# Rewrite of the row-wise ReLU-and-sum kernel: larger input chunks in three buffers, a ScalarE-to-VectorE pipeline for most chunks, and a tapered tail

A Trainium2 kernel in raw Bass, reviewed for correctness before it was run.

## The reference

~~~python
import numpy as np
def setup_inputs():
    batch, seq, dim = 32, 512, 1024
    return {
        "x": np.random.randn(batch, seq, dim).astype(np.float32),
    }
def reference(x: np.ndarray) -> np.ndarray:
    relu_x = np.maximum(x, 0)
    return np.sum(relu_x, axis=-1).astype(np.float32)
import numpy as _np_drawn
_drawn = setup_inputs
def setup_inputs():
    _np_drawn.random.seed(29391719)
    return _drawn()
~~~

## The kernel before

This version passed the check below.

~~~python
from contextlib import ExitStack
import concourse.bass as bass
from concourse import mybir
P = 128
CHUNKS = [8] * 15 + [4, 2, 1, 1]
NB = 4
def kernel_body(
    nc: bass.Bass,
    x: bass.AP,
    out: bass.AP,
):
    fp32 = mybir.dt.float32
    ALU = mybir.AluOpType
    AF = mybir.ActivationFunctionType
    B, S, D = x.shape
    rows = B * S
    J = rows // P
    chunks = list(CHUNKS)
    assert sum(chunks) == J
    CHMAX = max(chunks)
    nchunks = len(chunks)
    assert nchunks >= NB
    xv = x.rearrange("b s d -> (b s) d").rearrange("(p j) d -> p j d", p=P)
    ov = out.rearrange("b s -> (b s)").rearrange("(p j) -> p j", p=P)
    def split_rows(nr):
        ndve = (nr * 52 + 51) // 100
        return ndve, nr - ndve
    with ExitStack() as ctx:
        buf = ctx.enter_context(nc.sbuf_tensor("buf", [P, NB, CHMAX, D], fp32))
        res = ctx.enter_context(nc.sbuf_tensor("res", [P, J], fp32))
        sem_in = [ctx.enter_context(nc.semaphore(f"sem_in{i}")) for i in range(NB)]
        sem_v = [ctx.enter_context(nc.semaphore(f"sem_v{i}")) for i in range(NB)]
        sem_a = [ctx.enter_context(nc.semaphore(f"sem_a{i}")) for i in range(NB)]
        sem_out = ctx.enter_context(nc.semaphore("sem_out"))
        block = ctx.enter_context(nc.Block("main_block"))
        fills = [0] * NB
        v_done = [0] * NB
        a_done = [0] * NB
        last_v = None
        last_a = None
        plan = []
        joff = 0
        for nr in chunks:
            b = fills[0] * 0 + (len(plan) % NB)
            k = fills[b]
            fills[b] += 1
            ndve, nact = split_rows(nr)
            d = dict(
                nr=nr,
                b=b,
                k=k,
                j=joff,
                ndve=ndve,
                nact=nact,
                wait_v=v_done[b],
                wait_a=a_done[b],
            )
            if ndve > 0:
                v_done[b] += 1
                last_v = (b, v_done[b])
            if nact > 0:
                a_done[b] += 1
                last_a = (b, a_done[b])
            plan.append(d)
            joff += nr
        @block.sync
        def _(eng):
            for p_ in plan:
                b, k, nr, j = p_["b"], p_["k"], p_["nr"], p_["j"]
                if k > 0:
                    if p_["wait_v"] > 0:
                        eng.wait_ge(sem_v[b], p_["wait_v"])
                    if p_["wait_a"] > 0:
                        eng.wait_ge(sem_a[b], p_["wait_a"])
                eng.dma_start(
                    out=buf[:, b, :nr, :], in_=xv[:, j : j + nr, :]
                ).then_inc(sem_in[b], 16)
            assert last_v is not None and last_a is not None
            eng.wait_ge(sem_v[last_v[0]], last_v[1])
            eng.wait_ge(sem_a[last_a[0]], last_a[1])
            eng.dma_start(out=ov[:, :], in_=res[:, :]).then_inc(sem_out, 16)
            eng.wait_ge(sem_out, 16)
        @block.vector
        def _(vec):
            for p_ in plan:
                b, k, nr, j, ndve = p_["b"], p_["k"], p_["nr"], p_["j"], p_["ndve"]
                if ndve == 0:
                    continue
                vec.wait_ge(sem_in[b], 16 * (k + 1))
                ins = None
                for r in range(ndve):
                    ins = vec.tensor_scalar(
                        out=buf[:, b, r, :],
                        in0=buf[:, b, r, :],
                        scalar1=0.0,
                        scalar2=None,
                        op0=ALU.max,
                        op1=ALU.add,
                        accum_out=res[:, j + r : j + r + 1],
                    )
                ins.then_inc(sem_v[b], 1)
        @block.scalar
        def _(act):
            for p_ in plan:
                b, k, nr, j, ndve, nact = (
                    p_["b"],
                    p_["k"],
                    p_["nr"],
                    p_["j"],
                    p_["ndve"],
                    p_["nact"],
                )
                if nact == 0:
                    continue
                act.wait_ge(sem_in[b], 16 * (k + 1))
                ins = None
                for r in range(ndve, nr):
                    ins = act.activation(
                        buf[:, b, r, :],
                        buf[:, b, r, :],
                        AF.Relu,
                        accum_out=res[:, j + r : j + r + 1],
                    )
                ins.then_inc(sem_a[b], 1)
_INS = ['x']
_OUTS = [((32, 512), 'float32')]
def kernel(**inputs):
    import numpy as _np
    import concourse.bacc as _bacc
    from concourse import mybir as _mybir
    from concourse.bass_utils import run_bass_kernel_spmd as _run
    nc = _bacc.Bacc("TRN2", target_bir_lowering=False, num_devices=1)
    arrays, args = {}, []
    for name in _INS:
        a = _np.ascontiguousarray(inputs[name])
        if a.dtype.kind in "iu":
            a = a.astype(_np.int64)
        arrays[f"in_{name}_dram"] = a
        args.append(nc.dram_tensor(f"in_{name}_dram", a.shape, _mybir.dt.from_np(a.dtype), kind="ExternalInput").ap())
    for i, (shape, dtype) in enumerate(_OUTS):
        dt = _mybir.dt.from_np(_np.dtype(dtype))
        args.append(nc.dram_tensor(f"out_{i}_dram", shape, dt, kind="ExternalOutput").ap())
    kernel_body(nc, *args)
    r = _run(nc, [arrays], core_ids=[0])
    got = tuple(r.results[0][f"out_{i}_dram"] for i in range(len(_OUTS)))
    return got[0]
~~~

## The change

The kernel loads x in seven chunks of 16 rows per partition through three SBUF buffers, then a tail of 8, 4, 2 and 1 rows and a last row in two halves. For the first six chunks ScalarE applies ReLU in place in steps of 2, 6 and 8 rows, and VectorE sums each step with one `tensor_reduce`. The seventh chunk and the tail alternate rows between the engines with fused ReLU and accumulation. The first half of the last row is summed into an extra column beside the second half, so one more pass gives the complete sum.

~~~diff
--- before.py
+++ after.py
@@ -1,128 +1,107 @@
-from contextlib import ExitStack
 import concourse.bass as bass
 from concourse import mybir
 P = 128
-CHUNKS = [8] * 15 + [4, 2, 1, 1]
-NB = 4
+D = 1024
+BIG = 16
+NBIG = 7
+NTWO = 6
+NB = 3
+STEPS = [2, 6, 8]
+TAIL = [8, 4, 2, 1]
+LAST = [512, 512]
 def kernel_body(
     nc: bass.Bass,
     x: bass.AP,
     out: bass.AP,
 ):
     fp32 = mybir.dt.float32
     ALU = mybir.AluOpType
     AF = mybir.ActivationFunctionType
-    B, S, D = x.shape
-    rows = B * S
-    J = rows // P
-    chunks = list(CHUNKS)
-    assert sum(chunks) == J
-    CHMAX = max(chunks)
-    nchunks = len(chunks)
-    assert nchunks >= NB
+    X = mybir.AxisListType.X
+    B, S, _ = x.shape
+    J = B * S // P
+    assert BIG * NBIG + sum(TAIL) + 1 == J and sum(LAST) == D
     xv = x.rearrange("b s d -> (b s) d").rearrange("(p j) d -> p j d", p=P)
     ov = out.rearrange("b s -> (b s)").rearrange("(p j) -> p j", p=P)
-    def split_rows(nr):
-        ndve = (nr * 52 + 51) // 100
-        return ndve, nr - ndve
-    with ExitStack() as ctx:
-        buf = ctx.enter_context(nc.sbuf_tensor("buf", [P, NB, CHMAX, D], fp32))
-        res = ctx.enter_context(nc.sbuf_tensor("res", [P, J], fp32))
-        sem_in = [ctx.enter_context(nc.semaphore(f"sem_in{i}")) for i in range(NB)]
-        sem_v = [ctx.enter_context(nc.semaphore(f"sem_v{i}")) for i in range(NB)]
-        sem_a = [ctx.enter_context(nc.semaphore(f"sem_a{i}")) for i in range(NB)]
-        sem_out = ctx.enter_context(nc.semaphore("sem_out"))
-        block = ctx.enter_context(nc.Block("main_block"))
-        fills = [0] * NB
-        v_done = [0] * NB
-        a_done = [0] * NB
-        last_v = None
-        last_a = None
-        plan = []
-        joff = 0
-        for nr in chunks:
-            b = fills[0] * 0 + (len(plan) % NB)
-            k = fills[b]
-            fills[b] += 1
-            ndve, nact = split_rows(nr)
-            d = dict(
-                nr=nr,
-                b=b,
-                k=k,
-                j=joff,
-                ndve=ndve,
-                nact=nact,
-                wait_v=v_done[b],
-                wait_a=a_done[b],
-            )
-            if ndve > 0:
-                v_done[b] += 1
-                last_v = (b, v_done[b])
-            if nact > 0:
-                a_done[b] += 1
-                last_a = (b, a_done[b])
-            plan.append(d)
-            joff += nr
-        @block.sync
-        def _(eng):
-            for p_ in plan:
-                b, k, nr, j = p_["b"], p_["k"], p_["nr"], p_["j"]
-                if k > 0:
-                    if p_["wait_v"] > 0:
-                        eng.wait_ge(sem_v[b], p_["wait_v"])
-                    if p_["wait_a"] > 0:
-                        eng.wait_ge(sem_a[b], p_["wait_a"])
-                eng.dma_start(
-                    out=buf[:, b, :nr, :], in_=xv[:, j : j + nr, :]
-                ).then_inc(sem_in[b], 16)
-            assert last_v is not None and last_a is not None
-            eng.wait_ge(sem_v[last_v[0]], last_v[1])
-            eng.wait_ge(sem_a[last_a[0]], last_a[1])
-            eng.dma_start(out=ov[:, :], in_=res[:, :]).then_inc(sem_out, 16)
-            eng.wait_ge(sem_out, 16)
-        @block.vector
-        def _(vec):
-            for p_ in plan:
-                b, k, nr, j, ndve = p_["b"], p_["k"], p_["nr"], p_["j"], p_["ndve"]
-                if ndve == 0:
-                    continue
-                vec.wait_ge(sem_in[b], 16 * (k + 1))
-                ins = None
-                for r in range(ndve):
-                    ins = vec.tensor_scalar(
-                        out=buf[:, b, r, :],
-                        in0=buf[:, b, r, :],
-                        scalar1=0.0,
-                        scalar2=None,
-                        op0=ALU.max,
-                        op1=ALU.add,
-                        accum_out=res[:, j + r : j + r + 1],
-                    )
-                ins.then_inc(sem_v[b], 1)
-        @block.scalar
-        def _(act):
-            for p_ in plan:
-                b, k, nr, j, ndve, nact = (
-                    p_["b"],
-                    p_["k"],
-                    p_["nr"],
-                    p_["j"],
-                    p_["ndve"],
-                    p_["nact"],
-                )
-                if nact == 0:
-                    continue
-                act.wait_ge(sem_in[b], 16 * (k + 1))
-                ins = None
-                for r in range(ndve, nr):
-                    ins = act.activation(
-                        buf[:, b, r, :],
-                        buf[:, b, r, :],
-                        AF.Relu,
-                        accum_out=res[:, j + r : j + r + 1],
-                    )
-                ins.then_inc(sem_a[b], 1)
+    buf = nc.alloc_sbuf_tensor("buf", [P, NB, BIG, D], fp32)
+    last = nc.alloc_sbuf_tensor("last", [P, LAST[1] + 1], fp32)
+    res = nc.alloc_sbuf_tensor("res", [P, J], fp32)
+    n_in = NBIG + len(TAIL) + 2
+    s_in = [nc.alloc_semaphore(f"s_in{i}") for i in range(n_in)]
+    s_act = nc.alloc_semaphore("s_act")
+    s_dve = nc.alloc_semaphore("s_dve")
+    s_part = nc.alloc_semaphore("s_part")
+    s_tact = nc.alloc_semaphore("s_tact")
+    s_tdve = nc.alloc_semaphore("s_tdve")
+    s_out = nc.alloc_semaphore("s_out")
+    sp, act, dve = nc.sync, nc.scalar, nc.vector
+    tb = NBIG % NB
+    for c in range(NBIG + 1):
+        if c >= NB:
+            sp.wait_ge(s_dve, len(STEPS) * (c - NB + 1))
+        if c < NBIG:
+            sp.dma_start(
+                out=buf[:, c % NB, :, :], in_=xv[:, c * BIG : (c + 1) * BIG, :]
+            ).then_inc(s_in[c], 16)
+    r = 0
+    tail = []
+    for i, n in enumerate(TAIL):
+        sp.dma_start(
+            out=buf[:, tb, r : r + n, :],
+            in_=xv[:, NBIG * BIG + r : NBIG * BIG + r + n, :],
+        ).then_inc(s_in[NBIG + i], 16)
+        tail.append((r, n, s_in[NBIG + i]))
+        r += n
+    sp.dma_start(
+        out=buf[:, tb, r, 0 : LAST[0]], in_=xv[:, J - 1, 0 : LAST[0]]
+    ).then_inc(s_in[-2], 16)
+    sp.dma_start(out=last[:, 0 : LAST[1]], in_=xv[:, J - 1, LAST[0] : D]).then_inc(
+        s_in[-1], 16
+    )
+    for c in range(NTWO):
+        b, r = c % NB, 0
+        act.wait_ge(s_in[c], 16)
+        for i, n in enumerate(STEPS):
+            t = buf[:, b, r : r + n, :]
+            act.activation(t, t, AF.Relu).then_inc(s_act, 1)
+            dve.wait_ge(s_act, len(STEPS) * c + i + 1)
+            dve.tensor_reduce(
+                out=res[:, c * BIG + r : c * BIG + r + n], in_=t, axis=X, op=ALU.add
+            ).then_inc(s_dve, 1)
+            r += n
+    def on_act(t, acc):
+        return act.activation(t, t, AF.Relu, accum_out=acc)
+    def on_dve(t, acc):
+        return dve.tensor_scalar(
+            out=t, in0=t, scalar1=0.0, scalar2=None, op0=ALU.max, op1=ALU.add, accum_out=acc
+        )
+    j0 = NBIG * BIG
+    for c in range(NTWO, NBIG):
+        act.wait_ge(s_in[c], 16)
+        dve.wait_ge(s_in[c], 16)
+        for i in range(BIG):
+            f = on_act if i % 2 else on_dve
+            f(buf[:, c % NB, i, :], res[:, c * BIG + i : c * BIG + i + 1])
+    for r, n, s in tail:
+        act.wait_ge(s, 16)
+        if n > 1:
+            dve.wait_ge(s, 16)
+        for i in range(r, r + n):
+            f = on_act if n == 1 or (i - r) % 2 else on_dve
+            ins = f(buf[:, tb, i, :], res[:, j0 + i : j0 + i + 1])
+            if f is on_act:
+                last_act = ins
+    last_act.then_inc(s_tact, 1)
+    dve.wait_ge(s_in[-2], 16)
+    on_dve(buf[:, tb, BIG - 1, 0 : LAST[0]], last[:, LAST[1] : LAST[1] + 1]).then_inc(s_part, 1)
+    dve.wait_ge(s_part, 1)
+    dve.wait_ge(s_in[-1], 16)
+    on_dve(last[:, :], res[:, J - 1 : J]).then_inc(s_tdve, 1)
+    sp.wait_ge(s_tact, 1)
+    sp.wait_ge(s_tdve, 1)
+    sp.dma_start(out=ov[:, :], in_=res[:, :]).then_inc(s_out, 16)
+    sp.wait_ge(s_out, 16)
 _INS = ['x']
 _OUTS = [((32, 512), 'float32')]
 def kernel(**inputs):
     import numpy as _np
~~~

## The check

The check is the build for the chip, then a run in the instruction-level simulator with its race detector on. The run must end, and the outputs must be finite and agree with the reference within bounds. The ways it can end:

A. it passes
B. a data race: two accesses to the same memory (SBUF, PSUM or DRAM) that nothing orders, a PSUM bank conflict among them
C. a semaphore race: a wait that different increments can meet, or an increment or clear that is not ordered with a wait and can change what the wait sees
D. deadlock or hang: instructions wait on each other for ever, whether the build finds the cycle, the simulator stops, or the run times out
E. NaN or inf turns up in an output or on the way
F. wrong values: finite, but they differ from the reference by more than the check allows
G. a read of memory that was never written or still holds another tile's data, or an access out of bounds
H. the build refuses the kernel: no space, an operand or instruction that the hardware rules do not allow, or a check of the builder such as low-precision accumulation
I. the chip stops the program with an error

## The review, before the run

**Space and coverage.** J is 128, and 16·7 + 15 + 1 = 128, so the assert holds. `buf` takes 3·16·4096 = 196608 bytes per partition, `last` 2052 and `res` 512. The total is about 194.5 KiB. The Trainium skill page "SBUF — State Buffer" gives about 208 KiB usable, so it fits. `res` columns 0–95 come from `tensor_reduce`, 96–111 from chunk 6, 112–126 from the tail, and 127 from the final pass. No column stays unwritten.

**Buffer reuse.** The load of chunk c ≥ 3 waits for `len(STEPS) * (c - NB + 1)`. That is 3, 6, 9 and 12 for c = 3 to 6, and 15 for the pass at c = 7, which only waits.
- Each of chunks 0–5 adds exactly 3 to `s_dve`, so 3(c−2) means chunks 0 to c−3 are reduced. Chunk c−3 is the previous user of slot c % 3.
- The tail uses `tb` = 1, last held by chunk 4. A value of 15 covers chunks 0–4.
- Chunk 6 never increments `s_dve`, and no wait needs it to, since the maximum waited for is 15 of 18.
- ScalarE's in-place writes are covered transitively. Each reduce sits behind `dve.wait_ge(s_act, len(STEPS) * c + i + 1)`, and its own increment releases SP.

**Semaphores.** Each `s_in[i]` belongs to one DMA and is waited for at its full 16. `s_act` is incremented only by ScalarE and `s_dve` only by VectorE, both in program order. An intermediate value therefore names one increment. The earlier kernel already used intermediate counts from one engine in this way.

**Deadlock.** SP's first three loads need nothing. The load of chunk 3 needs only chunk 0's reduces, and so on. The waits form a chain without a cycle. `s_part` is waited for by the engine that increments it, but the increment comes from an earlier instruction.

**Chunk 6 and tail.** Both engines wait on `s_in[c]` and touch alternate rows and separate `res` columns. In the tail VectorE skips the wait for n = 1, where every row goes to ScalarE. `last_act` is the row at i = 14, ScalarE's final instruction. The `r` used in the half-row DMA is 15, which agrees with `BIG - 1` in the compute.

**Last row.** The first half accumulates into `last[:, 512]`, while the DMA fills `last[:, 0:512]`. These bytes are disjoint, so their missing order is harmless. The second pass reads column 512 on the same engine that has just written it. The skill page "VectorE: DVE Perf Modes" warns that this read-after-write needs a semaphore, and `dve.wait_ge(s_part, 1)` supplies it. `dve.wait_ge(s_in[-1], 16)` covers the other 512 columns. The partial sum is non-negative, so the second `max` leaves it unchanged.

**Final store.** SP waits on `s_tact` and `s_tdve`, each carried by the last instruction of its engine. Earlier writes to `res` precede them in the same in-order stream. The earlier version relied on the same argument, with one increment after several rows.

**Shapes and rules.** `t` is [128, n, 1024] and reduces over X to [128, n]. The largest activation has 8192 elements per partition, far below the 64K limit. All data is fp32, and in-place operands coincide exactly. The fused calls keep the earlier form, so `accum_out` needs no initial value.

**Numerics.** These are fp32 sums of 1024 non-negative values. A different order of addition matters only at rounding level.

**Least trusted.** The change drops `nc.Block` and the context managers. Instructions go straight onto `nc.sync`, `nc.scalar` and `nc.vector`, with `alloc_sbuf_tensor` and `alloc_semaphore`. If ScalarE's default bias reads a constant set up before the kernel, it depends on the builder's own start-up ordering. Next comes the DMA with exactly 64 KiB contiguous per partition. The DMA page describes trouble only for rows longer than that, and 16384 elements divide evenly if a cut is needed.

Chances: A 88%, B 4%, C 1%, D 1%, E 0.5%, F 1%, G 1%, H 3%, I 0.5%.

Forecast: A

## The result

The version passed the check. It also gave the right result on a Trainium2 chip.

## Which parts matter

Each of these was run through the same check:

- the change without its part at lines 1 to 1 (from `from contextlib import ExitStack`) of the kernel before: passed the check

## Why

The change stands on five places. Each is held by a line and by counts that agree.

**Slot reuse.** Chunks 0 to 6 take slots 0, 1, 2, 0, 1, 2, 0, and the tail takes `tb = NBIG % NB`, which is 1. SP waits with `sp.wait_ge(s_dve, len(STEPS) * (c - NB + 1))`. For c = 3 to 7 the values are 3, 6, 9, 12 and 15. Each of chunks 0 to 5 adds three to `s_dve`, in VectorE's order, so these values mean chunks 0, 1, 2, 3 and 4 are reduced. Those are the previous users of the slots filled next.

The loop runs to `range(NBIG + 1)` so that the pass c = 7 waits for 15 without loading a chunk. With `range(NBIG)` the last wait would be 12, and the tail would be loaded into slot 1 with chunk 4 still possibly in use. That slip was not run.

**ScalarE to VectorE.** VectorE never waits on `s_in` for chunks 0 to 5. It needs only `dve.wait_ge(s_act, len(STEPS) * c + i + 1)`, because ScalarE first waits `act.wait_ge(s_in[c], 16)` and then increments after its in-place ReLU. The same chain lets `s_dve` alone release the slot. ScalarE's write of a step comes before the reduce of that step, and the reduce comes before SP's new load. Dropping `i` from the wait value would let a reduce read rows whose ReLU is not finished (not run).

**Input semaphores.** `n_in` is 13. The chunks use 0 to 6, the tail 7 to 10, and the two half rows 11 and 12, reached as `s_in[-2]` and `s_in[-1]`. Each serves one DMA, so reaching 16 has one meaning.

**The last row.** The first half's sum goes to column 512 of `last`, while the DMA of the second half writes columns 0 to 511. These bytes do not overlap. The second pass reads column 512 on the engine that wrote it, and `dve.wait_ge(s_part, 1)` orders the two. `dve.wait_ge(s_in[-1], 16)` covers the other columns.

The values hold as well. The partial sum is a sum of ReLU outputs, so the second `ALU.max` with 0 leaves it alone. A partial sum that could be negative would be clipped here.

**The final store.** `s_tact` rides on the last ScalarE row, saved as `last_act`, and `s_tdve` on the last VectorE pass. Chunk 6 and most tail rows signal nothing of their own. Their writes to `res` are covered because they come earlier in the same engine's stream. The kernel before also put one increment after several rows, and it passed.

The columns of `res` are all written: 0 to 95 by the reduces, 96 to 111 by chunk 6, 112 to 126 by the tail, and 127 by the last pass.

The one run with a part left out kept the unused `ExitStack` import and passed. It settles nothing about the schedule. The evidence shows that the whole version passes and gives the right result on the chip. It does not show by experiment which waits are indispensable, and says nothing about speed.

## On a chip

The chip run gave the right result, so nothing is open for that run, but a right result there does not exercise every timing of the three engines and the DMAs. One place where timing could matter is the read of column 512 of `last`: the Trainium skill's page "VectorE: DVE Perf Modes" reports stale same-engine reads on trn2 where no semaphore stands between writer and reader. The code has that semaphore in `s_part`.

## The review in hindsight

The forecast was right. The deciding step was to count the reuse waits with real numbers, including the pass that "only waits": it tied 15 to chunk 4, the last holder of the tail's slot. The review also saw that ScalarE's writes are covered through the reduces, and that column 512 needs a same-engine wait and has one.

The place it trusted least, the removal of `nc.Block` and the context managers, held in both the check and the chip run. It could not be closed from the code shown, and keeping a small doubt there was fair. The 64 KiB runs per partition were also harmless, as the review's reading of the DMA limit suggested.

## What to carry to other kernels

When a kernel moves to fewer, larger buffers with counted semaphores, write out for each load the slot's previous user and the exact count that proves it finished, and do the same for a tail that borrows a slot. Where one engine's signal stands for two engines, check that it comes after the other engine's work on the same bytes. Where a VectorE result is read back by the next VectorE instruction, check that a semaphore wait on the writer or an explicit drain stands between them.
